# A change to a kernel

A Trainium2 kernel in raw Bass. Each change is traced through the code before it is run; then its result is given, and at the end why.

## The inputs

From the reference program:

~~~python
D_MODEL = 1024
BATCH = 1
SEQ = 256
DEPTH = 2
N_MIXERS = 2
N_RWKV_LAYERS = (DEPTH + 1) // 2
N_SB_LAYERS = DEPTH // 2
HEAD_DIM = 64
N_HEADS = D_MODEL // HEAD_DIM
D_DECAY_LORA = 64
D_AAA_LORA = 64
D_GATE_LORA = 128
N_TOKEN_SHIFT_MIX = 6
LNX_EPS = 64e-5
Q_BLOCK = 128
N_EXPERTS = 64
TOP_K = 8
D_EXPERT = D_MODEL // 4
D_SHARED = D_MODEL // 4
ROUTED_SCALE = 2.5
EXPERT_BLOCK = 128
RMS_EPS = 1e-6
N_ADA = 6
kernel_name = 'hybrid_rwkv7_stickbreak_moe_block'
_drawn_inputs = setup_inputs
def setup_inputs(seed: int = 0) -> dict:
    key = jax.random.key(seed)
    ks = iter(jax.random.split(key, 48))
    nrm = lambda shape, s: jax.random.normal(next(ks), shape, jnp.float32) * s
    D, NR, NS, L = D_MODEL, N_RWKV_LAYERS, N_SB_LAYERS, DEPTH
    E, F, FS = N_EXPERTS, D_EXPERT, D_SHARED
    inv = lambda n: float(n) ** -0.5
    return {
        'x': nrm((BATCH, SEQ, D), 1.0),
        'c': nrm((BATCH, D), 1.0),
        'ada_w': nrm((L, D, N_ADA * D), 0.5 * inv(D)),
        'ada_b': nrm((L, N_ADA * D), 0.02),
        'norm_pre_mix': 1.0 + nrm((L, D), 0.05),
        'norm_post_mix': 1.0 + nrm((L, D), 0.05),
        'norm_pre_ffn': 1.0 + nrm((L, D), 0.05),
        'norm_post_ffn': 1.0 + nrm((L, D), 0.05),
        'rwkv_mu': jax.random.uniform(next(ks), (NR, N_TOKEN_SHIFT_MIX, D), jnp.float32),
        'rwkv_w_rkv': nrm((NR, 3, D, D), inv(D)),
        'rwkv_w_w1': nrm((NR, D, D_DECAY_LORA), inv(D)),
        'rwkv_w_w2': nrm((NR, D_DECAY_LORA, D), 0.5 * inv(D_DECAY_LORA)),
        'rwkv_w0': jax.random.uniform(next(ks), (NR, D), jnp.float32, -6.0, -1.0),
        'rwkv_w_a1': nrm((NR, D, D_AAA_LORA), inv(D)),
        'rwkv_w_a2': nrm((NR, D_AAA_LORA, D), 0.5 * inv(D_AAA_LORA)),
        'rwkv_a0': nrm((NR, D), 0.1),
        'rwkv_w_g1': nrm((NR, D, D_GATE_LORA), inv(D)),
        'rwkv_w_g2': nrm((NR, D_GATE_LORA, D), inv(D_GATE_LORA)),
        'rwkv_k_k': 0.85 + nrm((NR, D), 0.05),
        'rwkv_k_a': 1.0 + nrm((NR, D), 0.05),
        'rwkv_r_k': nrm((NR, N_HEADS, HEAD_DIM), 0.1),
        'rwkv_lnx_g': 1.0 + nrm((NR, D), 0.05),
        'rwkv_lnx_b': nrm((NR, D), 0.01),
        'rwkv_w_o': nrm((NR, D, D), inv(D)),
        'sb_w_qkv': nrm((NS, D, 3 * D), inv(D)),
        'sb_w_o': nrm((NS, D, D), inv(D)),
        'moe_w_router': nrm((L, D, E), inv(D)),
        'moe_router_bias': nrm((L, E), 0.01),
        'moe_w_gate': nrm((L, E, D, F), inv(D)),
        'moe_w_up': nrm((L, E, D, F), inv(D)),
        'moe_w_down': nrm((L, E, F, D), inv(F)),
        'moe_ws_gate': nrm((L, D, FS), inv(D)),
        'moe_ws_up': nrm((L, D, FS), inv(D)),
        'moe_ws_down': nrm((L, FS, D), inv(FS)),
    }
def setup_inputs(seed=0):
    import zlib
    import numpy as np
    out = dict(_drawn_inputs(seed))
    spreads = {}
    factors = {'rwkv_lnx_b': 2.943}
    for name, (base, spread) in spreads.items():
        noise = np.random.default_rng([zlib.crc32(name.encode()), seed]).standard_normal(out[name].shape)
        drawn = base * np.exp(spread * noise) if base else spread * noise
        out[name] = __import__('jax').numpy.asarray(drawn.astype(out[name].dtype))
    for name, factor in factors.items():
        out[name] = (out[name] * factor).astype(out[name].dtype)
    return out
~~~

## The kernel

This version passes the check below. Parts that the changes do not touch are left out, as marked.

~~~python
from contextlib import ExitStack
import math
import concourse.bass as bass
from concourse import mybir
F32 = mybir.dt.float32
BF16 = mybir.dt.bfloat16
I32 = mybir.dt.int32
F32R = mybir.dt.float32r
ALU = mybir.AluOpType
ACT = mybir.ActivationFunctionType
AX = mybir.AxisListType
P = 128
STOP = 4
def hybrid_trunk(nc, a, out):
    _, S, D = a["x"].shape
    TT = S // P
    KC = D // P
    HD = a["rwkv_r_k"].shape[2]
    H = D // HD
    FC = D // P
    E = a["moe_w_gate"].shape[1]
    F = a["moe_w_gate"].shape[3]
    FK = F // P
    LW, LA, LG = a["rwkv_w_w1"].shape[2], a["rwkv_w_a1"].shape[2], a["rwkv_w_g1"].shape[2]
    NB = 512
# ... lines 26 to 37 left out
    NADA = a["ada_w"].shape[2] // NB
    assert TT == 2 and KC == 8 and HD == 64 and F == 256 and NADA == 12
    with ExitStack() as ctx:
        def sb(name, shape):
            return ctx.enter_context(nc.sbuf_tensor(name, shape, F32))
        def sem(name):
            return ctx.enter_context(nc.semaphore(name))
        PS = ctx.enter_context(nc.psum_tensor("PS", [P, 8, NB], F32))
        x = sb("x", [P, TT, D])
        mt = sb("mt", [P, 5, D])
        h = sb("h", [P, TT, D])
        hT = sb("hT", [P, KC, S + 1])
        ident = sb("ident", [P, P])
        upto = sb("upto", [P, 2, P])
        cumx = sb("cumx", [P, 2, P])
        fromj = sb("fromj", [P, P])
        ones = sb("ones", [P, P])
# ... lines 55 to 59 left out
        apart, arow = mt[:, 4, NB:2 * NB], mt[0:1, 3, :].rearrange("p (b c) -> p b c", b=2)
# ... lines 61 to 65 left out
        hs = sb("hs", [P, 4, TT * H])
# ... lines 67 to 78 left out
        with nc.sbuf_tensor("below", [P, RK * 256], F32), nc.sbuf_tensor("ypart", [P, 2, D], F32R) as ypart, nc.sbuf_tensor("pickT", [P, 2, TT, P], F32R) as pickT:
            pass
        arena = sb("arena", [P, AK * 256])
        def at(kib, *dims):
            n = 1
            for d in dims:
                n *= d
            v = arena[:, int(kib * 256):int(kib * 256) + n]
            names = "abcd"[:len(dims)]
            if len(dims) == 1:
                return v
            return v.rearrange(f"p ({' '.join(names)}) -> p {' '.join(names)}", **dict(zip(names, dims)))
        def slot(s, *dims):
            return at(24 * s, *dims)
        xs = [at(16, KC, S), at(40, KC, S)]
        xx = at(64, KC, S)
        w1w, w1a, w1g = at(72, KC, LW), at(74, KC, LA), at(76, KC, LG)
        w2w, w2a, w2g = at(80, D), at(84, D), at(88, D)
        t1 = at(92, 3, S)
        r_, k_, v_, g_, a_, sig = (at(96 + 8 * i, TT, D) for i in range(6))
        kkrow, karow, rkrow = at(144, D), at(148, D), at(152, D)
        ART = at(48, FC, TT, 2, P)
        bT, kT = at(64, FC, S), at(72, FC, S)
        tmpX, tmpY = at(80, TT, D), at(88, TT, D)
        ARB = at(80, TT * H, P)
        AAB = at(136, TT * H, P)
        AAB_end = 152
        TB = at(18, TT * H, 32)
        U = at(42, 2, NB)
        S0T = at(46, FC, HD)
        acc = at(152, 2, NB)
        DT = h[:, 0, :].rearrange("p (s t) -> p s t", s=32)
        TTi = h[:, 1, :].rearrange("p (s t) -> p s t", s=32)
        SK = [mt[:, 2 - i, :].rearrange("p (f q c) -> p f q c", f=2, q=2) for i in range(2)]
        o_ = r_
# ... lines 114 to 121 stand in the diff
            for d in dims:
                n *= d
            v = arena[:, int(kib * 256):int(kib * 256) + n // 2].bitcast(BF16)
            names = "abcd"[:len(dims)]
            return v.rearrange(f"p ({' '.join(names)}) -> p {' '.join(names)}", **dict(zip(names, dims)))
        yG = at(108, TT, D)
        diags = [at(120 if s == 0 else 146, TT, P) for s in range(STOP)]
        cols = cumx[:].rearrange("p a b -> p (a b)")[:, 0:3 * 3 * KC].rearrange("p (s n k) -> p s n k", s=3, n=3)
        cols0 = mt[:, 1, 0:3 * KC].rearrange("p (n k) -> p n k", n=3)
        hpart = [half_at(108 + 4 * i, TT, D) for i in range(3)]
        hrest = at(120, TT, D)
# ... lines 133 to 139 left out
        gsil = at(96, TT, F)
# ... lines 141 to 146 left out
        zmask = mt[:, 1, NB:NB + 384]
# ... lines 148 to 152 left out
        mod_dram = nc.dram_tensor("mod_rows", [2 * NADA, NB], F32, kind="Internal").ap()
        ring_in = [sem(f"ring_in{i}") for i in range(4)]
        ring2_in = [sem(f"ring2_in{i}") for i in range(4)]
        down_in = [[sem(f"down_in{l}_{i}") for i in range(4)] for l in range(2)]
        moe_sems = [{n: sem(f"{n}{l}") for n in ("pick_ok", "gather_mm", "xg_act", "xg_dve", "pickT_mm", "pickT_ok", "gslot_ok", "gateup_mm", "sg_ok", "hidp_ok",
                                                 "hidpT_mm", "hidT2_ok", "y_mm", "yhi_ok", "ylo_ok")} for l in range(2)]
        hb_ok = sem("hb_ok"); gpart_ok = sem("gpart_ok"); hhi_ok = sem("hhi_ok"); hmid_ok = sem("hmid_ok"); hr_ok = sem("hr_ok"); mask_ok = sem("mask_ok"); pos_mm = sem("pos_mm"); flag_ok = sem("flag_ok"); idx_mm = sem("idx_mm"); hit_ok = sem("hit_ok")
        list_mm = sem("list_mm"); list_ok = sem("list_ok")
        x_in = sem("x_in"); router_in = sem("router_in"); ccol_in = sem("ccol_in"); adab_in = sem("adab_in"); small_in = sem("small_in"); lora_in = sem("lora_in"); rows_in = sem("rows_in")
        mpre_in = sem("mpre_in"); mpost_in = sem("mpost_in"); lnx_in = sem("lnx_in")
        const_ok = sem("const_ok"); eps_ok = sem("eps_ok"); pool_step = sem("pool_step"); crep_ok = sem("crep_ok"); triA_ok = sem("triA_ok")
        ada_mm = sem("ada_mm"); ada_part = sem("ada_part"); ada_row_mm = sem("ada_row_mm"); ada_row = sem("ada_row")
        mod_stored = [sem("mod_stored0"), sem("mod_stored1")]
        y_ok = sem("y_ok"); sqy_ok = sem("sqy_ok"); gy_ok = sem("gy_ok"); ssy_ok = sem("ssy_ok"); x_tile = sem("x_tile"); ssx_ok = sem("ssx_ok"); diag_ok = sem("diag_ok")
        cols_in = [sem(f"cols_in{s}") for s in range(1, STOP)]; cols0_ok = sem("cols0_ok")
        h_ready = sem("h_ready"); h_half = sem("h_half")
        tr_mm = sem("tr_mm"); tr_act = sem("tr_act"); tr_dve = sem("tr_dve")
        xs_ready = sem("xs_ready"); lora1_mm = sem("lora1_mm"); lora1_ok = sem("lora1_ok")
        lora2_mm = sem("lora2_mm"); lora2_ok = sem("lora2_ok")
        proj_mm = sem("proj_mm"); out_mm = sem("out_mm"); proj_ok = sem("proj_ok")
        cum_mm = sem("cum_mm"); decay_ok = sem("decay_ok"); kss_ready = sem("kss_ready"); knorm_ok = sem("knorm_ok")
        xy_free = sem("xy_free"); tok_ready = sem("tok_ready")
        sb_mm = sem("sb_mm"); sb_ok = sem("sb_ok"); sk_mm = sem("sk_mm"); sk_ok = sem("sk_ok"); xo_mm = sem("xo_mm")
        ti_init = sem("ti_init"); tb_ok = sem("tb_ok")
# ... lines 177 to 183 stand in the diff
        def stored(i):
            return 16 * ((i - 4) // 2 + 1)
        x_d = a["x"].rearrange("b (t p) d -> p (b t) d", p=P)
        out_d = out.rearrange("b (t p) d -> p (b t) d", p=P)
        def tile_of(w, block):
            return w.rearrange("(p k) n -> p k n", k=KC)[:, :, block * NB:(block + 1) * NB]
        def row_on_all(v, n):
            return v.rearrange("(o n) -> o n", o=1).broadcast_to([P, n])
        ring, arrivals = [], [0] * 4
# ... lines 193 to 196 left out
        def ada_copy(s, i):
            return [(slot(s, KC, NB), tile_of(a["ada_w"][i // NADA], i % NADA))]
        def expert_copies(s, gate, up, down):
            half = KC * F
            base = slot(s, 2 * half + FK * D)
            return [(base[:, 0:half], gate.rearrange("(p k) f -> p (k f)", k=KC)),
                    (base[:, half:2 * half], up.rearrange("(p k) f -> p (k f)", k=KC)),
                    (base[:, 2 * half:], down.rearrange("(p c) d -> p (c d)", c=FK))]
        ada_at, proj_at = {}, {}
        for i, s in zip(range(4), (0, 1, 2, 0)):
            ada_at[i] = ring_item(s, ada_copy(s, i), [(ada_mm, 1)] if i == 3 else [])
        for j, s in enumerate((1, 2, 0, 1, 2, 0)):
            free = (ada_mm, (2, 3, 4)[j]) if j < 3 else (proj_mm, j - 2)
            proj_at[j] = ring_item(s, [(slot(s, KC, NB), tile_of(a["rwkv_w_rkv"][0, j // HB], j % HB))], [free])
        for i in range(4, 2 * NADA):
            s = 1 - i % 2
            free = (proj_mm, i) if i == 4 else (proj_mm, 6) if i == 5 else (ada_mm, i - 1)
            ada_at[i] = ring_item(s, ada_copy(s, i), [free])
        for j in range(HB):
            s = 1 - j
            proj_at[6 + j] = ring_item(s, [(slot(s, KC, NB), tile_of(a["rwkv_w_o"][0], j))], [(ada_mm, 23 + j)])
# ... lines 218 to 222 left out
        for j, s in enumerate(qslots):
            free = [] if j < 4 else [(proj_mm, 6 + j - 4 + 1)]
            proj_at[8 + j] = ring_item(s, [(slot(s, KC, NB), tile_of(a["sb_w_qkv"][0], j))], free)
        for j, s in enumerate((3, 0)):
            proj_at[14 + j] = ring_item(s, [(slot(s, KC, NB), tile_of(a["sb_w_o"][0], j))], [(proj_mm, 6 + 2 + j + 1)])
# ... lines 228 to 230 left out
        def _(sp):
            def run(items, arrive):
                for s, copies, free in items:
                    for sm, v in free:
                        sp.wait_ge(sm, v)
                    for dst, src in copies:
                        sp.dma_start(dst, src).then_inc(arrive[s], 16)
            def moe(layer):
                arrive = (ring_in, ring2_in)[layer]
                y_mm = moe_sems[layer]["y_mm"]
                first = 2 if layer == 0 else 1
# ... lines 242 to 248 stand in the diff
                def expert(e, s):
                    gate, up, down = expert_copies(s, a["moe_w_gate"][layer, e], a["moe_w_up"][layer, e], a["moe_w_down"][layer, e])
                    sp.dma_start(*gate).then_inc(arrive[s], 16)
                    sp.dma_start(*up).then_inc(arrive[s], 16)
                    sp.dma_start(*down).then_inc(arrive_down[s], 16)
                def expert_at_register(e, s, parts, arrived):
                    half = KC * F
                    base = slot(s, 2 * half + FK * D)
                    for lo, hi, w in ((0, half, "moe_w_gate"), (half, 2 * half, "moe_w_up"), (2 * half, 2 * half + FK * D, "moe_w_down"))[parts]:
                        src = a[w][layer].rearrange("e (p k) f -> p e (k f)", p=P)[:, bass.ds(e, 1), :]
                        sp.dma_start(base[:, lo:hi].rearrange("p (o f) -> p o f", o=1), src).then_inc(arrived[s], 16)
                def two_at_register(e, q, gateup_free, down_free):
                    sp.wait_ge(gateup_mm, gateup_free)
                    for m in range(2):
                        expert_at_register(e[m], (first + 1 + q + m) % 4, slice(0, 2), arrive)
                    sp.wait_ge(y_mm, down_free)
                    for m in range(2):
                        expert_at_register(e[m], (first + 1 + q + m) % 4, slice(2, 3), arrive_down)
# ... lines 267 to 273 stand in the diff
                sp.wait_ge(down_mm, UNITS * (layer + 1))
                expert(3, first)
                with sp.Fori(1, R0 - 1) as j:
                    for q in (0, 2):
                        two_at_register([sp.snap(j * 4 + q + m) for m in range(2)], q, j * 2 + (q // 2 - 1), j * 4 + (q - 2))
                sp.wait_ge(list_ok, layer + 1)
                end = sp.value_load(rounds[0:1, 0:1], min_val=R0, max_val=R0 + EXTRA)
                last_free = sp.value_load(rounds[0:1, 1:2], min_val=4 * R0 - 2, max_val=4 * (R0 + EXTRA) - 2)
                last_gateup_free = sp.value_load(rounds[0:1, 2:3], min_val=2 * R0 - 1, max_val=2 * (R0 + EXTRA) - 1)
                def listed(j, q):
                    return sp.value_load(lists[0:1, 0, bass.ds(j * 4 + (q + 4 - E), 1)], min_val=0, max_val=E - 1)
                with sp.Fori(R0 - 1, end) as j:
# ... lines 286 to 288 left out
                if layer == 0:
                    sp.wait_ge(y_mm, sp.snap(end * 4))
                    run(ring[ring2_start:ring2_start + 2], ring2_in)
                    sp.wait_ge(gateup_mm, sp.snap(end * 2 + 1))
                    run(ring[ring2_start + 2:ring2_start + 4], ring2_in)
            sp.dma_start(x[:], x_d).then_inc(x_in, 16)
# ... lines 295 to 297 left out
            if STOP >= 3:
                run(ring[ring2_start + 4:], ring2_in)
            if STOP >= 4:
                moe(1)
            for t in range(TT):
                sp.wait_ge(x_tile, 2 * (STOP - 1) + t + 1)
                sp.dma_start(out_d[:, t:t + 1, :], x[:, t:t + 1, :]).then_inc(x_out, 16)
            sp.wait_ge(x_out, 16 * TT)
        @block.gpsimd
        def _(pool):
            steps = [0]
            def link(ins):
                steps[0] += 1
                ins.then_inc(pool_step, 1)
                pool.wait_ge(pool_step, steps[0])
# ... lines 313 to 315 left out
            link(g.memset(ident[:], 0.0))
            for q in range(4):
                link(g.memset(sel[32 * q:32 * q + 1, :], 1.0))
            link(g.affine_select(out=ident[:], in_=ident[:], compare_op=ALU.not_equal, fill=1.0, base=0, pattern=[[-1, P]], channel_multiplier=1))
            g.affine_select(out=sel[:], in_=sel[:], compare_op=ALU.not_equal, fill=1.0, base=-BIAS0, pattern=[[-1, 2 * NADA]], channel_multiplier=1).then_inc(const_ok, 1)
            link(g.memset(ones[:], 1.0))
# ... lines 322 to 333 left out
            g.affine_select(out=fromj[:], in_=ones[:], compare_op=ALU.is_ge, fill=0.0, base=0, pattern=[[-1, P]], channel_multiplier=1).then_inc(const_ok, 1)
            pool.dma_start(mu[:], a["rwkv_mu"][0].rearrange("n (p k) -> p n k", k=KC)).then_inc(small_in, 16)
            pool.dma_start(cols0[:, 2, :], a["norm_pre_mix"][0].rearrange("(p k) -> p k", k=KC)).then_inc(mpre_in, 16)
            for dst, src in ((w1w, a["rwkv_w_w1"]), (w1a, a["rwkv_w_a1"]), (w1g, a["rwkv_w_g1"])):
                pool.dma_start(dst, src[0].rearrange("(p k) n -> p k n", k=KC)).then_inc(lora_in, 16)
# ... lines 339 to 343 left out
            for dst, n in ((kkrow, "rwkv_k_k"), (karow, "rwkv_k_a")):
                pool.dma_start(dst, row_on_all(a[n][0], D)).then_inc(rows_in, 16)
            pool.dma_start(rkrow, row_on_all(a["rwkv_r_k"][0].rearrange("h d -> (h d)"), D)).then_inc(rows_in, 16)
            def load_post(s):
# ... lines 348 to 352 left out
                pool.dma_start(mt[:, 3, :], row_on_all(flat[(off + 4) * NB:(off + 6) * NB], D)).then_inc(mpost_in, 16)
                pool.dma_start(mt[:, 4, :], row_on_all(a[gain][l], D)).then_inc(mpost_in, 16)
            pool.wait_ge(xs_ready, 1)
            pool.dma_start(mt[:, 0, :], row_on_all(a["rwkv_lnx_g"][0], D)).then_inc(lnx_in, 16)
# ... lines 357 to 360 left out
            pool.dma_start(mt[:, 1, :], row_on_all(a["rwkv_lnx_b"][0], D)).then_inc(lnx_in, 16)
# ... lines 362 to 365 left out
            for s in range(1, STOP):
                off = NADA // 2 * (s % 2) + NADA * (s // 2)
                gain = "norm_pre_mix" if s % 2 == 0 else "norm_pre_ffn"
                for n in range(2):
                    pool.dma_start(cols[:, s - 1, n, :], flat[(off + 2 * n) * NB:(off + 2 * n + 2) * NB].rearrange("(p k) -> p k", k=KC)).then_inc(cols_in[s - 1], 16)
                pool.dma_start(cols[:, s - 1, 2, :], a[gain][s // 2].rearrange("(p k) -> p k", k=KC)).then_inc(cols_in[s - 1], 16)
            for s in range(1, STOP):
                if s % 2:
                    pool.wait_ge(*((h_half, TT) if s == 1 else (h_ready, 1)))
# ... lines 375 to 379 left out
        def _(pe):
# ... lines 381 to 391 left out
            def ada_row_step(i):
                pe.wait_ge(ada_part, i + 1)
                if i < 4:
                    half = slice(64 * (i % 2), 64 * (i % 2) + 64)
# ... lines 396 to 436 left out
            def proj_tile(n, t, bank):
                s, v = proj_at[n]
                pe.wait_ge(ring2_in[s], v)
# ... lines 440 to 442 left out
            def proj(n, src, banks, free):
                s, v = proj_at[n]
                pe.wait_ge((ring_in if n < 8 else ring2_in)[s], v)
                for sm, val in free:
                    pe.wait_ge(sm, val)
                w = slot(s, KC, NB)
                for t in range(TT):
                    for k in range(KC):
                        last = mm(PS[:, banks[t], :], src(k, t), w[:, k, :], start=(k == 0), stop=(k == KC - 1))
                last.then_inc(proj_mm, 1)
            def hTsrc(k, t):
                return hT[:, k, 1 + t * P:1 + (t + 1) * P]
# ... lines 455 to 506 left out
            pe.wait_ge(proj_ok, 6)
# ... lines 508 to 606 left out
            def out_tile(n, t_set, t, j):
                sl, v = proj_at[n + j]
                pe.wait_ge((ring_in if n < 8 else ring2_in)[sl], v)
# ... lines 610 to 612 left out
                if j == HB - 1:
                    last.then_inc(y_ok, 1)
                elif t == TT - 1:
                    last.then_inc(out_mm, 1)
# ... lines 617 to 624 left out
            def moe(layer, t_set):
# ... lines 626 to 628 left out
                half = KC * F
# ... lines 630 to 661 left out
                mm(PS[0:E, 5, 1:2], mask[:, 1, :], ones[:, 0:1], start=False, stop=True, skip_group_check=True).then_inc(pos_mm, 1)
# ... lines 663 to 679 left out
                mm(PS[0:E, 6, 0:NW], ones[0:E, 0:E], efl[:, 1, :], start=False, stop=True).then_inc(idx_mm, 1)
# ... lines 681 to 684 left out
                mm(PS[0:1, 7, 2 * LIST:2 * LIST + NW], ones[0:E, 0:1], efl[:, 0, :], start=False, stop=True, skip_group_check=True).then_inc(list_mm, 1)
# ... lines 686 to 702 left out
                def combine(i, q):
                    pe.wait_ge(Q["yhi_ok"], i + 1)
                    pe.wait_ge(Q["ylo_ok"], i + 1)
                    for n in range(2):
                        for t in range(TT):
                            for b in range(HB):
                                last = mm(PS[:, 2 * t + b, :], pickT[:, q, t, :], ypart[:, n, b * NB:(b + 1) * NB], start=False, stop=False, skip_group_check=True)
                    return last
                def pair(j, q, peeled=False, final=False):
# ... lines 712 to 716 left out
                    for t in range(TT):
                        mm(PS[:, 5, t * P:(t + 1) * P], pick[q][:, t, :], ident_h, start=(t == 0), stop=(t == TT - 1), skip_group_check=True)
                        last = mm(PS[:, 5, 2 * P:2 * P + 6], pick[q][:, t, :], gpair[q][:, t, :, :].rearrange("p m n -> p (m n)"), start=False, stop=(t == TT - 1), skip_group_check=True)
# ... lines 720 to 722 left out
                    ws = [slot(s, 2, KC, F) for s in slots]
# ... lines 724 to 731 left out
                    for c in range(FK):
                        last = nc.tensor.transpose(PS[:, 5, (2 + c) * P:(3 + c) * P], hidp[:, c, :], ident[:])
# ... lines 734 to 741 left out
                    wd = [slot(s, 2 * half + FK * D)[:, 2 * half:].rearrange("p (c d) -> p c d", c=FK) for s in slots]
                    for b in range(HB):
                        for c in range(FK):
                            for m in range(2):
                                last = mm(PS[W * m:W * m + W, 6 + b, :], hidT[:, c, W * m:W * m + W], wd[m][:, c, b * NB:(b + 1) * NB], start=(c == 0), stop=(c == FK - 1))
# ... lines 747 to 754 left out
                for n, part_ok in enumerate(("yhi_ok", "ylo_ok")):
                    for b in range(HB):
                        pe.wait_ge(Q[part_ok], last_i + (1 + b))
                        for t in range(TT):
                            last = mm(PS[:, 2 * t + b, :], pickT[:, 0, t, :], ypart[:, n, b * NB:(b + 1) * NB], start=False, stop=False, skip_group_check=True)
                            if n == 1 and b == HB - 1:
                                last.then_inc(y_ok, 1)
            if STOP >= 2:
                moe(0, 6)
            if STOP >= 3:
# ... lines 765 to 769 left out
                turned_tile(7, 1)
                proj_tile(8, 1, 1).then_inc(proj_mm, 1)
                for n in range(1, 4):
                    proj(8 + n, hTsrc, (2 * (n % 2), 2 * (n % 2) + 1), [(proj_ok, 6 + n - 1)] if n >= 2 else [(x_tile, 4)])
                for n, part in ((8, 0), (9, 1)):
                    pe.wait_ge(proj_ok, 6 + 2 * (part + 1))
                    turn(n, (lambda q: lambda t, k: qkv[:, t, q * D + k * P:q * D + (k + 1) * P])(part))
                turned(9)
                pe.wait_ge(proj_ok, 10)
# ... lines 779 to 826 stand in the diff
                out_tile(14, 10, 0, 1)
                out_tile(14, 10, 1, 0)
                turn_x(11, 3, 0)
                out_tile(14, 10, 1, 1)
            if STOP >= 4:
                moe(1, 11)
        @block.scalar
        def _(act):
            fn = nc.scalar.activation
            steps = [0]
            def link(ins):
                steps[0] += 1
                ins.then_inc(act_step, 1)
                act.wait_ge(act_step, steps[0])
            def copy(out_, in_):
                return fn(out_, in_, ACT.Copy)
            def ada_part_step(i):
# ... lines 844 to 846 left out
                copy(apart[0:BIAS0], PS[0:BIAS0, 7, :]).then_inc(ada_part, 1)
            def ada_row_step(i):
# ... lines 849 to 853 left out
                copy(arow[:, i % 2, :], PS[0:1, 6, :]).then_inc(ada_row, 1)
# ... lines 855 to 861 left out
            def square_y(s, t, at_once=False):
                act.wait_ge(y_ok, 2 * s + t + 1)
                fn(h[:, t, :], PS[:, 2 * t:2 * t + 2, :], ACT.Square, accum_out=ss[:, 2 * s + 1, t:t + 1]).then_inc(sqy_ok, 1)
                act.wait_ge(sqy_ok, 2 * s + (TT - t if at_once else t + 1))
                fn(ms[:, 2 * s + 1, t:t + 1], ss[:, 2 * s + 1, t:t + 1], ACT.Sqrt, scale=1.0 / D, bias=eps[:]).then_inc(ssy_ok, 1)
            def square_x(s, t):
                act.wait_ge(*((x_tile, 2 * (s - 1) + t + 1) if s else (x_in, 16)))
                link(fn(h[:, t, :], x[:, t, :], ACT.Square, accum_out=ss[:, 2 * s, t:t + 1]))
                fn(ms[:, 2 * s, t:t + 1], ss[:, 2 * s, t:t + 1], ACT.Sqrt, scale=1.0 / D, bias=eps[:]).then_inc(ssx_ok, 1)
            def take_x(n, s, t):
                act.wait_ge(tr_mm, 4 * n + 2 * t + 1)
                for k in range(4):
                    last = fn(hT[:, k, 1 + t * P:1 + (t + 1) * P], PS[:, 4, k * P:(k + 1) * P], ACT.Identity, scale=cols[:, s - 1, 1, k:k + 1], bias=cols[:, s - 1, 0, k:k + 1])
                last.then_inc(tr_act, 1)
            def turn(n, dst, tiles=(0, 1)):
                for t in tiles:
                    act.wait_ge(tr_mm, 4 * n + 2 * t + 1)
                    copy(dst(t, 0), PS[:, 4, :].rearrange("p (k s) -> p k s", k=4)).then_inc(tr_act, 1)
# ... lines 880 to 883 left out
            def post_pre(s, t_set):
                for t in range(TT):
# ... lines 886 to 888 left out
                    fn(hpart[0][:, t, :].rearrange("p (k q) -> p k q", k=KC), by_chunk(x[:, t, :]), ACT.Copy, scale=rstd[:, 2 * (s + 1), t:t + 1]).then_inc(hhi_ok, 1)
# ... lines 890 to 900 left out
            act.dma_start(apart[BIAS0:APN], a["ada_b"].rearrange("l (n c) -> (l n) c", c=NB)).then_inc(adab_in, 16)
            act.wait_ge(ccol_in, 16)
            fn(ccol[:], ccol[:], ACT.Silu).then_inc(ccol_ok, 1)
            act.wait_ge(ccol_ok, 1)
            fn(crep[:], ccol[:].rearrange("p (k o) -> p k o", o=1).broadcast_to([P, KC, 32]), ACT.Copy).then_inc(crep_ok, 1)
# ... lines 906 to 917 left out
            for m, (dst, f1, f2, n1) in enumerate(((sig, ACT.Tanh, ACT.Sigmoid, LW), (a_, ACT.Copy, ACT.Sigmoid, LA), (g_, ACT.Sigmoid, ACT.Copy, LG))):
                act.wait_ge(lora1_mm, m + 1)
                fn(t1[0:n1, m, :], PS[0:n1, 5, 0:S], f1).then_inc(lora1_ok, 1)
                act.wait_ge(lora2_mm, m + 1)
                fn(dst.rearrange("p t (b c) -> p (t b) c", b=HB), PS[:, 0:4, :], f2).then_inc(lora2_ok, 1)
            for n in range(6):
                dst = (r_, k_, v_)[n // 2]
                b = n % 2
                if n == 5:
                    act.wait_ge(kss_ready, 1)
                    fn(hs[:, 1, :], hs[:, 0, :], ACT.Sqrt).then_inc(knorm_ok, 1)
# ... lines 929 to 931 left out
                    fn(tmpX.rearrange("p t (b c) -> p (t b) c", b=HB), sums, ACT.Exp, scale=DECAY).then_inc(decay_ok, 1)
                    fn(tmpY.rearrange("p t (b c) -> p (t b) c", b=HB), sums, ACT.Exp, scale=-DECAY).then_inc(decay_ok, 1)
                act.wait_ge(proj_mm, n + 1)
                copy(dst[:, :, b * NB:(b + 1) * NB], PS[:, 2 * b:2 * b + 2, :]).then_inc(proj_ok, 1)
                if n == 3:
                    act.wait_ge(cum_mm, 1)
                    fn(edec[:], PS[:, 5, 0:FC], ACT.Exp, scale=-DECAY).then_inc(decay_ok, 1)
            act.wait_ge(cum_mm, 3)
            fn(sig.rearrange("p t (b c) -> p (t b) c", b=HB), PS[:, 0:4, :], ACT.Exp, scale=-DECAY).then_inc(decay_ok, 1)
# ... lines 941 to 950 left out
            def head_std(t):
                act.wait_ge(lvar_ready, t + 1)
                fn(hs[:, 3, t * H:(t + 1) * H], hs[:, 2, t * H:(t + 1) * H], ACT.Sqrt).then_inc(lstd_ok, 1)
            for t in range(TT):
                for i in range(4):
# ... lines 956 to 961 left out
                    copy(acc[rows, 0, :], PS[rows, 0, :]).then_inc(acc_act, 1)
# ... lines 963 to 967 left out
                    copy(U[rows, 0, :], PS[rows, 2, :]).then_inc(u_act, 1)
# ... lines 969 to 971 left out
                copy(o_[:, t, :].rearrange("p (f q d) -> p q f d", f=FC, q=2), PS[:, 4:6, :].rearrange("p q (f d) -> p q f d", f=FC)).then_inc(o_ok, 1)
# ... lines 973 to 979 left out
            def moe(layer, s, t_set):
                act.wait_ge(hr_ok, TT * (layer + 1))
                copy(hpart[1], hrest).then_inc(hmid_ok, 1)
                act.wait_ge(log_mm, layer + 1)
                fn(rt[:, 0], PS[:, 6, 0:TT * E].rearrange("p (t e) -> p t e", t=TT), ACT.Sigmoid).then_inc(sc_ok, 1)
                for t in range(TT):
                    act.wait_ge(gu_mm, UNITS * layer + t + 1)
                    fn(gsil[:, t, :], PS[:, 2 * t, 0:F], ACT.Silu).then_inc(silu_ok, 1)
                for t in range(TT):
                    act.wait_ge(hidT_mm, UNITS * layer + t + 1)
                    copy(actT[:, t], PS[:, 6 + t, 0:F].rearrange("p (c s) -> p c s", c=FK)).then_inc(hidT_ok, 1)
                Q = moe_sems[layer]
                def take_picked(i, par):
                    act.wait_ge(Q["gather_mm"], i * 2 + 1)
                    for k in range(4):
                        last = fn(xg[par][:, k, :], PS[:, 4, k * P:(k + 1) * P], ACT.Identity, scale=cols[:, 2 * layer, 1, k:k + 1], bias=cols[:, 2 * layer, 0, k:k + 1])
                    last.then_inc(Q["xg_act"], 1)
                def y_parts(i):
                    act.wait_ge(Q["y_mm"], i * 2 + 2)
                    copy(ypart[:, 0, :].rearrange("p (b c) -> p b c", b=HB), PS[:, 6:8, :]).then_inc(Q["yhi_ok"], 1)
                def last_y_parts(i):
                    for b in range(HB):
                        act.wait_ge(Q["y_mm"], i * 2 + (1 + b))
                        copy(ypart[:, 0, b * NB:(b + 1) * NB], PS[:, 6 + b, :]).then_inc(Q["yhi_ok"], 1)
                def pair(i, par, final=False):
                    first_pair = isinstance(i, int) and i == 0
                    act.wait_ge(Q["pickT_mm"], i + 1)
                    copy(pickT[:, par], PS[:, 5, 0:TT * P].rearrange("p (t s) -> p t s", t=TT)).then_inc(Q["pickT_ok"], 1)
# ... lines 1008 to 1010 left out
                    fn(sg, PS[:, 4, 0:F], ACT.Silu).then_inc(Q["sg_ok"], 1)
                    if final:
                        fn(gsil[0:1, 0, 0:1], ident[0:1, 0:1], ACT.Sqrt)
                    act.wait_ge(Q["hidpT_mm"], i + 1)
                    copy(hidT, PS[:, 5, F:2 * F].rearrange("p (c s) -> p c s", c=FK)).then_inc(Q["hidT2_ok"], 1)
# ... lines 1016 to 1027 left out
            if STOP >= 2:
                moe(0, 1, 6)
            if STOP >= 3:
                post_pre_at_once(1, 7)
                def take_proj(n, bank):
                    act.wait_ge(proj_mm, 6 + n + 1)
                    fn(qkv[:, :, n * NB:(n + 1) * NB], PS[:, bank:bank + 2, :], ACT.Copy, scale=HD ** -0.5 if n < 2 else 1.0).then_inc(proj_ok, 1)
                for n in range(4):
                    take_proj(n, 2 * (n % 2))
# ... lines 1037 to 1063 stand in the diff
                moe(1, 3, 11)
                square_y_both(3)
        @block.vector
        def _(dve):
            V = nc.vector
            steps = [0]
            def link(ins):
                steps[0] += 1
                ins.then_inc(dve_step, 1)
                dve.wait_ge(dve_step, steps[0])
            def inverse_root(n, t):
                link(V.reciprocal(rstd[:, n, t:t + 1], ms[:, n, t:t + 1]))
            def turn_tile(n, t, dst):
                dve.wait_ge(tr_mm, 4 * n + 2 * t + 2)
                V.tensor_copy(dst(t, 1), PS[:, 5, :].rearrange("p (k s) -> p k s", k=4)).then_inc(tr_dve, 1)
            def turn(n, dst):
                for t in range(TT):
                    turn_tile(n, t, dst)
# ... lines 1082 to 1085 left out
            def post_gain(s):
                dve.wait_ge(mpost_in, 32 * (s + 1))
                link(V.tensor_tensor(mt[:, 3, :], mt[:, 3, :], mt[:, 4, :], ALU.mult))
# ... lines 1089 to 1091 left out
            def gain_y(s, t, at_once=False):
                dve.wait_ge(*((y_ok, 2 * s + 1) if at_once and t == 0 else (sqy_ok, 2 * s + (1 if at_once else t + 1))))
                V.tensor_tensor(yG[:, t, :].rearrange("p (b c) -> p b c", b=HB), PS[:, 2 * t:2 * t + 2, :], mt[:, 3, :].rearrange("p (b c) -> p b c", b=HB), ALU.mult).then_inc(gy_ok, 1)
# ... lines 1095 to 1099 left out
            def scale_x(s, t):
                dve.wait_ge(ssx_ok, 2 * s + t + 1)
                inverse_root(2 * s, t)
                V.tensor_scalar(diags[s][:, t, :], ident[:], rstd[:, 2 * s, t:t + 1], None, ALU.mult).then_inc(diag_ok, 1)
# ... lines 1104 to 1108 left out
            def post_pre(s, t_set):
                post_gain(s)
                pre_gain(s + 1)
                for t in range(TT):
# ... lines 1113 to 1117 left out
                    V.scalar_tensor_tensor(out=hrest[:, t, :].rearrange("p (k q) -> p k q", k=KC), in0=x[:, t, :].rearrange("p (q k) -> p k q", k=KC), scalar=rstd[:, 2 * (s + 1), t:t + 1],
                                           in1=hpart[0][:, t, :].rearrange("p (k q) -> p k q", k=KC), op0=ALU.mult, op1=ALU.subtract).then_inc(hr_ok, 1)
# ... lines 1120 to 1141 left out
            for k in range(4, KC):
                last = V.tensor_scalar(hT[:, k, 1:1 + S].rearrange("p (t s) -> p t s", t=TT), PS[:, 4:6, (k - 4) * P:(k - 3) * P], cols0[:, 1, k:k + 1], cols0[:, 0, k:k + 1], ALU.mult, ALU.add)
# ... lines 1144 to 1149 left out
            for m, n in enumerate((3, 4, 5, 0, 1, 2)):
                if m >= 2:
                    if m <= 4:
                        dve.wait_ge(lora1_mm, m - 1)
                    else:
                        dve.wait_ge(proj_mm, 2)
# ... lines 1156 to 1164 left out
            dve.wait_ge(proj_ok, 4)
# ... lines 1166 to 1170 left out
            V.tensor_reduce(hs[:, 0, :], heads(tmpX), AX.X, ALU.add).then_inc(kss_ready, 1)
# ... lines 1172 to 1255 left out
            for t in range(TT):
# ... lines 1257 to 1282 left out
                if t == 0:
                    dve.wait_ge(st_mm, 1)
                    V.tensor_tensor(S0T, PS[:, 2, :].rearrange("p (f d) -> p f d", f=FC), edec[:].rearrange("p (f o) -> p f o", o=1).broadcast_to([P, FC, HD]), ALU.mult).then_inc(s0_ok, 1)
# ... lines 1286 to 1295 left out
            def moe(layer, s, t_set):
                sc, biased, rest, mask, chosen, gates = (rt[:, i] for i in range(6))
                dve.wait_ge(hmid_ok, layer + 1)
                V.tensor_tensor(hpart[2], hrest, hpart[1], ALU.subtract).then_inc(hb_ok, 1)
# ... lines 1300 to 1320 left out
                for t in range(TT):
                    dve.wait_ge(silu_ok, UNITS * layer + t + 1)
                    V.tensor_tensor(actp[:, t].rearrange("p c q -> p q c"), PS[:, 2 * t, F:2 * F].rearrange("p (q c) -> p q c", c=FK),
                                    gsil[:, t, :].rearrange("p (q c) -> p q c", c=FK), ALU.mult).then_inc(hid_ok, 1)
# ... lines 1325 to 1391 left out
                def y_parts(i):
                    dve.wait_ge(Q["yhi_ok"], i + 1)
                    V.tensor_tensor(ypart[:, 1, :].rearrange("p (b c) -> p b c", b=HB), PS[:, 6:8, :], ypart[:, 0, :].bitcast(F32).rearrange("p (b c) -> p b c", b=HB), ALU.subtract).then_inc(Q["ylo_ok"], 1)
                def last_y_parts(i):
                    halves_ = [slice(b * NB, (b + 1) * NB) for b in range(HB)]
                    for b in range(HB):
                        dve.wait_ge(Q["yhi_ok"], i + (1 + b))
                        V.tensor_tensor(ypart[:, 1, halves_[b]], PS[:, 6 + b, :], ypart[:, 0, halves_[b]].bitcast(F32), ALU.subtract).then_inc(Q["ylo_ok"], 1)
# ... lines 1400 to 1432 left out
            if STOP >= 2:
                moe(0, 1, 6)
            if STOP >= 3:
                pre_gain(2)
                post_pre_at_once(1, 7)
                V.memset(zmask[:, P:2 * P], 0.0)
                V.tensor_scalar(zmask[:, 0:P], upto[:, 0, :], -1.0, 1e30, ALU.add, ALU.mult)
                link(V.tensor_scalar(zmask[:, 2 * P:384], upto[:, 0, :], -1.0, 1e30, ALU.add, ALU.mult))
                for n in (8, 9):
# ... lines 1442 to 1477 stand in the diff
                moe(1, 3, 11)
                for t in range(TT):
                    gain_y(3, t, True)
                for t in range(TT):
                    add_x(3, t, True)
_IN = ['x', 'c', 'ada_w', 'ada_b', 'norm_pre_mix', 'norm_post_mix', 'norm_pre_ffn', 'norm_post_ffn', 'rwkv_mu', 'rwkv_w_rkv',
       'rwkv_w_w1', 'rwkv_w_w2', 'rwkv_w0', 'rwkv_w_a1', 'rwkv_w_a2', 'rwkv_a0', 'rwkv_w_g1', 'rwkv_w_g2', 'rwkv_k_k',
       'rwkv_k_a', 'rwkv_r_k', 'rwkv_lnx_g', 'rwkv_lnx_b', 'rwkv_w_o', 'sb_w_qkv', 'sb_w_o', 'moe_w_router',
       'moe_router_bias', 'moe_w_gate', 'moe_w_up', 'moe_w_down', 'moe_ws_gate', 'moe_ws_up', 'moe_ws_down']
# ... lines 1487 to 1500 left out
~~~

## The check

Each version is built for the chip and then run in the instruction-level simulator with its race detector on. The run must end, and the outputs must be finite and agree with the reference within bounds. A version can fail by a data race, a semaphore race, a deadlock, NaN or inf, wrong values, a read of memory that it has not written, or a refusal by the build. The simulator fills memory that was never written with NaN and refuses most reads of bytes that still belong to an earlier tile.

## Change 1, to the kernel above

~~~diff
--- before.py
+++ after.py
@@ -114,8 +114,8 @@
         lnsq = at(48, TT, D)
         qkv = at(96, TT, 3 * D)
         qkT = at(120, 2 * FC, S)
-        zsb = [at(136, 4, 384), at(142, 4, 384), at(16, 4, 384)]
-        spb = [at(148, 4, 384), mt[:, 0:2, :].rearrange("p a b -> p (a b)")[:, 0:1536].rearrange("p (a b) -> p a b", a=4), at(88, 4, 384)]
+        zsb = [at(136, 4, 384), at(142, 4, 384), at(16, 4, 384), at(108, 4, 384)]
+        spb = [at(148, 4, 384), mt[:, 0:2, :].rearrange("p a b -> p (a b)")[:, 0:1536].rearrange("p (a b) -> p a b", a=4), at(88, 4, 384), at(96, 4, 384)]
         posm = at(107, TT, E)
         def half_at(kib, *dims):
             n = 1
@@ -177,7 +177,7 @@
         xacc_mm = sem("xacc_mm"); acc_act = sem("acc_act"); acc_dve = sem("acc_dve"); ub_mm = sem("ub_mm"); u_act = sem("u_act"); u_dve = sem("u_dve")
         o_mm = sem("o_mm"); o_ok = sem("o_ok"); st_mm = sem("st_mm"); s0_ok = sem("s0_ok")
         lvar_ready = sem("lvar_ready"); lstd_ok = sem("lstd_ok")
-        ccol_ok = sem("ccol_ok"); o_taken = sem("o_taken"); z_mm = sem("z_mm"); z_ok = sem("z_ok"); l_ok = sem("l_ok"); sp_ok = sem("sp_ok"); rc_mm = sem("rc_mm"); ez_ok = sem("ez_ok"); w_ok = sem("w_ok"); pv_mm = sem("pv_mm")
+        ccol_ok = sem("ccol_ok"); v_mm = sem("v_mm"); v_ok = sem("v_ok"); z_mm = sem("z_mm"); z_ok = sem("z_ok"); l_ok = sem("l_ok"); sp_ok = sem("sp_ok"); rc_mm = sem("rc_mm"); ez_ok = sem("ez_ok"); w_ok = sem("w_ok"); pv_mm = sem("pv_mm")
         log_mm = sem("log_mm"); sc_ok = sem("sc_ok"); gates_ok = sem("gates_ok")
         gu_mm = sem("gu_mm"); silu_ok = sem("silu_ok"); hid_ok = sem("hid_ok"); hidT_mm = sem("hidT_mm"); hidT_ok = sem("hidT_ok"); down_mm = sem("down_mm")
         dve_step = sem("dve_step"); act_step = sem("act_step"); x_out = sem("x_out")
@@ -242,7 +242,7 @@
                 if layer == 0:
                     sp.wait_ge(h_half, TT)
                 else:
-                    sp.wait_ge(proj_mm, 11)
+                    sp.wait_ge(v_mm, 2)
                 for dst, src in expert_copies(first, a["moe_ws_gate"][layer], a["moe_ws_up"][layer], a["moe_ws_down"][layer]):
                     sp.dma_start(dst, src).then_inc(arrive[first], 16)
                 gateup_mm, arrive_down = moe_sems[layer]["gateup_mm"], down_in[layer]
@@ -267,7 +267,7 @@
                 if layer == 0:
                     waits = [(proj_mm, 6), (y_ok, 2), (out_mm, 1)]
                 else:
-                    waits = [(proj_mm, 12), (out_mm, 2), (y_ok, 6)]
+                    waits = [(v_mm, 4), (out_mm, 2), (y_ok, 6)]
                 for e in range(3):
                     sp.wait_ge(*waits[e])
                     expert(e, (first + 1 + e) % 4)
@@ -779,48 +779,61 @@
                 def z_scores(g):
                     if g:
                         pe.wait_ge(z_ok, g)
-                    if g == 3:
-                        pe.wait_ge(o_taken, 1)
                     for j in range(4):
                         fc, p = 2 * g + j // 2, j % 2
                         q, k = qkT[64 * p:64 * p + 64, fc, :], qkT[64 * p:64 * p + 64, FC + fc, :]
                         mm(PS[:, j, 0:S], k[:, 0:P], q, start=True, stop=True, skip_group_check=True)
                         last = mm(PS[:, j, S:S + P], k[:, P:S], q[:, P:S], start=False, stop=True, skip_group_check=True)
                     last.then_inc(z_mm, 1)
-                def tail_sums(g):
+                def v_half(b, t):
+                    s, v = proj_at[12 + b]
+                    if t == 0:
+                        pe.wait_ge(ring2_in[s], v)
+                    if b:
+                        pe.wait_ge(v_ok, t + 1)
+                    for k in range(KC):
+                        last = mm(PS[:, 6 + t, :], hTsrc(k, t), slot(s, KC, NB)[:, k, :], start=(k == 0), stop=(k == KC - 1))
+                    last.then_inc(v_mm, 1)
+                def tail_sums(g, half):
                     pe.wait_ge(sp_ok, g + 1)
-                    pe.wait_ge(*((ez_ok, g) if g else (proj_ok, 12)))
-                    for j in range(4):
-                        mm(PS[:, 4 + j, 0:384], fromj[:], spb[g % 3][:, j, :], start=True, stop=False, skip_group_check=True)
-                        last = mm(PS[:, 4 + j, P:S], ones[:], spb[g % 3][:, j, S:384], start=False, stop=True, skip_group_check=True)
+                    if g or half:
+                        pe.wait_ge(ez_ok, 2 * g + half)
+                    for j in (2 * half, 2 * half + 1):
+                        mm(PS[:, 4 + j % 2, 0:384], fromj[:], spb[g][:, j, :], start=True, stop=False, skip_group_check=True)
+                        last = mm(PS[:, 4 + j % 2, P:S], ones[:], spb[g][:, j, S:384], start=False, stop=True, skip_group_check=True)
                     last.then_inc(rc_mm, 1)
                 def weigh_v(g):
                     pe.wait_ge(w_ok, g + 1)
-                    pe.wait_ge(z_ok, min(g + 3, 4))
-                    if g:
-                        pe.wait_ge(o_taken, g)
+                    pe.wait_ge(v_ok, 2 * (g // 2) + 2)
+                    if g == 0:
+                        pe.wait_ge(z_ok, 4)
                     for j in range(4):
                         hd = 4 * g + j
-                        w = spb[g % 3][:, j, :]
+                        w, c = spb[g][:, j, :], j * P
                         v0, v1 = (qkv[:, t, 2 * D + hd * HD:2 * D + (hd + 1) * HD] for t in range(TT))
-                        mm(PS[:, j, 384:384 + HD], w[:, 0:P], v0, start=True, stop=True, skip_group_check=True)
-                        mm(PS[:, j, 384 + HD:NB], w[:, P:2 * P], v0, start=False, stop=False, skip_group_check=True)
-                        last = mm(PS[:, j, 384 + HD:NB], w[:, 2 * P:384], v1, start=False, stop=True, skip_group_check=True)
+                        mm(PS[:, g, c:c + HD], w[:, 0:P], v0, start=(j == 0), stop=True, skip_group_check=True)
+                        mm(PS[:, g, c + HD:c + P], w[:, P:2 * P], v0, start=False, stop=False, skip_group_check=True)
+                        last = mm(PS[:, g, c + HD:c + P], w[:, 2 * P:384], v1, start=False, stop=True, skip_group_check=True)
                     last.then_inc(pv_mm, 1)
                 z_scores(0)
-                proj(12, hTsrc, (6, 7), [])
+                v_half(0, 0)
                 z_scores(1)
-                proj(13, hTsrc, (4, 5), [])
+                v_half(0, 1)
+                tail_sums(0, 0)
                 z_scores(2)
-                tail_sums(0)
-                tail_sums(1)
+                tail_sums(0, 1)
+                v_half(1, 0)
+                tail_sums(1, 0)
+                z_scores(3)
+                tail_sums(1, 1)
+                v_half(1, 1)
+                tail_sums(2, 0)
+                tail_sums(2, 1)
                 weigh_v(0)
-                z_scores(3)
-                tail_sums(2)
-                weigh_v(1)
-                tail_sums(3)
-                weigh_v(2)
-                weigh_v(3)
+                tail_sums(3, 0)
+                tail_sums(3, 1)
+                for g in range(1, 4):
+                    weigh_v(g)
                 pe.wait_ge(h_ready, 1)
                 turn(10, hsrc)
                 out_tile(14, 10, 0, 0)
@@ -1037,27 +1050,30 @@
                 for n in (8, 9):
                     turn(n, (lambda o: lambda t, b: qkT[:, o + 4 * b:o + 4 * b + 4, t * P:(t + 1) * P])((n - 8) * FC))
                 def log_part(g):
-                    b = spb[g % 3]
+                    b = spb[g]
                     act.wait_ge(z_ok, g + 1)
-                    if g == 3:
-                        act.wait_ge(pv_mm, 1)
-                    link(fn(b, zsb[g % 3], ACT.Abs))
+                    link(fn(b, zsb[g], ACT.Abs))
                     link(fn(b, b, ACT.Exp, scale=-1.0))
                     fn(b, b, ACT.Ln, bias=1.0).then_inc(l_ok, 1)
                 def weights(g):
-                    act.wait_ge(ez_ok, g + 1)
-                    fn(spb[g % 3], zsb[g % 3], ACT.Exp).then_inc(w_ok, 1)
+                    act.wait_ge(ez_ok, 2 * g + 2)
+                    fn(spb[g], zsb[g], ACT.Exp).then_inc(w_ok, 1)
+                def take_v(b, t):
+                    act.wait_ge(v_mm, 2 * b + t + 1)
+                    copy(qkv[:, t, 2 * D + b * NB:2 * D + (b + 1) * NB], PS[:, 6 + t, :]).then_inc(v_ok, 1)
                 log_part(0)
-                take_proj(4, 6)
+                take_v(0, 0)
                 log_part(1)
-                take_proj(5, 4)
+                take_v(0, 1)
                 weights(0)
                 log_part(2)
+                take_v(1, 0)
+                log_part(3)
                 weights(1)
-                log_part(3)
+                take_v(1, 1)
                 weights(2)
                 weights(3)
-                fn(gsil[0:1, 0, 0:1], ident[0:1, 0:1], ACT.Sqrt)
+                fn(hs[0:1, 0, 0:1], ident[0:1, 0:1], ACT.Sqrt)
                 turn(10, hdst)
                 post_pre(2, 11)
             if STOP >= 4:
@@ -1442,36 +1458,39 @@
                     turn(n, (lambda o: lambda t, b: qkT[:, o + 4 * b:o + 4 * b + 4, t * P:(t + 1) * P])((n - 8) * FC))
                 def take_z(g):
                     dve.wait_ge(z_mm, g + 1)
-                    if g == 3:
-                        dve.wait_ge(w_ok, 1)
-                    V.tensor_tensor(zsb[g % 3], PS[:, 0:4, 0:384], zmask.rearrange("p (o c) -> p o c", o=1).broadcast_to([P, 4, 384]), ALU.add).then_inc(z_ok, 1)
+                    V.tensor_tensor(zsb[g], PS[:, 0:4, 0:384], zmask.rearrange("p (o c) -> p o c", o=1).broadcast_to([P, 4, 384]), ALU.add).then_inc(z_ok, 1)
                 def softplus(g):
                     dve.wait_ge(l_ok, g + 1)
-                    V.scalar_tensor_tensor(out=spb[g % 3], in0=zsb[g % 3], scalar=0.0, in1=spb[g % 3], op0=ALU.max, op1=ALU.add).then_inc(sp_ok, 1)
-                def log_weights(g):
-                    dve.wait_ge(rc_mm, g + 1)
-                    V.tensor_tensor(zsb[g % 3], zsb[g % 3], PS[:, 4:8, 0:384], ALU.subtract).then_inc(ez_ok, 1)
+                    V.scalar_tensor_tensor(out=spb[g], in0=zsb[g], scalar=0.0, in1=spb[g], op0=ALU.max, op1=ALU.add).then_inc(sp_ok, 1)
+                def log_weights(g, half):
+                    dve.wait_ge(rc_mm, 2 * g + half + 1)
+                    z = zsb[g][:, 2 * half:2 * half + 2, :]
+                    V.tensor_tensor(z, z, PS[:, 4:6, 0:384], ALU.subtract).then_inc(ez_ok, 1)
                 def take_o(g):
                     dve.wait_ge(pv_mm, g + 1)
                     for t in range(TT):
                         dst = h[:, t, :].rearrange("p (k j q) -> p j q k", k=KC, j=H)[:, 4 * g:4 * g + 4]
-                        last = V.tensor_copy(dst, PS[:, 0:4, 384 + t * HD:384 + (t + 1) * HD].rearrange("p j (q k) -> p j q k", k=KC))
-                    last.then_inc(o_taken if g < 3 else h_ready, 1)
+                        last = V.tensor_copy(dst, PS[:, g, :].rearrange("p (j t q k) -> p t j q k", j=4, t=TT, k=KC)[:, t])
+                    if g == 3:
+                        last.then_inc(h_ready, 1)
                 for g in range(2):
                     take_z(g)
                     softplus(g)
+                log_weights(0, 0)
                 take_z(2)
-                log_weights(0)
-                log_weights(1)
+                log_weights(0, 1)
+                log_weights(1, 0)
+                take_z(3)
+                log_weights(1, 1)
                 softplus(2)
+                softplus(3)
+                log_weights(2, 0)
+                log_weights(2, 1)
                 take_o(0)
-                take_z(3)
-                log_weights(2)
-                softplus(3)
-                take_o(1)
-                log_weights(3)
-                take_o(2)
-                take_o(3)
+                log_weights(3, 0)
+                log_weights(3, 1)
+                for g in range(1, 4):
+                    take_o(g)
                 turn(10, hdst)
                 post_pre(2, 11)
             if STOP >= 4:
~~~

### Trace

1. Hunks in order.
 - `zsb[3]` at 108 KiB and `spb[3]` at 96 KiB are added.
 - Semaphore `o_taken` goes; `v_mm` and `v_ok` come.
 - SP's MoE layer 1 waits move from `proj_mm` 11 and 12 to `v_mm` 2 and 4.
 - PE: `v_half` (banks 6, 7), `tail_sums` by halves (banks 4, 5), `weigh_v(g)` in bank g, new order.
 - ACT: `take_v`, `spb[g]`, new order, dummy Sqrt into `hs`.
 - DVE: `log_weights` by halves, `take_o` from bank g, new order.

2. Do the new buffers hit live data? Each is 4·384·4 = 6144 B, 6 KiB. `qkv` is at 96 with 12 KiB per t: t=0 has q 96–100, k 100–104, v 104–108; t=1 has q 108–112, k 112–116, v 116–120. `spb[3]` covers 96–102 and `zsb[3]` covers 108–114, so both lie over q and k and clear of v. The last readers of q and k are the PE transposes of `turn(8..9)`. `zsb[3]` is written after `dve.wait_ge(z_mm, g + 1)` = 4, and `spb[3]` after `z_ok` 4. The Trainium skill's TensorE page says matmuls complete in program order, so `z_mm` 4 covers those transposes. ACT's writes of q and k are covered by `pe.wait_ge(proj_ok, 10)` ahead of the scores. `qkT` is 120–136, `zsb[0]` 136–142: disjoint.

3. What later reuses 96–102 and 108–114? `gsil` is at 96, and the old dummy Sqrt would have written it while PE reads `spb[3]`; the diff moves that write to `hs`. `yG` and `hpart[0]` at 108 come in `post_pre(2)`; `yG` is multiplied from PSUM after `y_ok`, which follows `h_ready`, which follows `weigh_v(3)` and `w_ok` 4. `hpart[0]` is written by ACT after its own wait for `y_ok`, which follows `w_ok` 4 of its `weights(3)` read in the same way. The dummy write into `hs[0:1, 0, 0:1]` lands on a statistic of the RWKV phase, whose printed readers are long finished. Uses of `hs` in left-out lines cannot be checked.

4. Are the projection counts still met? `proj_mm` now ends at 10: 6 from r, k, v, then 7 to 10 from blocks 8 to 11. Ring waits ask for 7 and 8 (`6 + j - 4 + 1`, j = 4, 5) and 9 and 10 (`6 + 2 + j + 1`), all reached. `proj_ok` ends at 10, and the printed wait for 12 is gone. SP's `v_mm` 2 means both t of block 12 are done, the old meaning of `proj_mm` 11; `v_mm` 4 replaces 12 likewise. `qslots` is left out, but each slot is released by the same block as before.

5. `v_half` in detail. (0,0) writes bank 6, (0,1) bank 7, (1,0) bank 6 after `v_ok` 1, (1,1) bank 7 after `v_ok` 2. `take_v(b,t)` waits `v_mm` 2b+t+1 and copies bank 6+t to columns 2048+512b, width 512, ending at 3072 for b=1. The t=1 call skips the weight wait, but t=0 on the same queue made it. Bank reuse is guarded.

6. `tail_sums` in banks 4 and 5. Half 0 uses j = 0, 1; half 1 uses j = 2, 3; `j % 2` gives banks 4, 5. Before each call but the first PE waits `ez_ok` 2g+half: (0,1) 1, (1,0) 2, (3,1) 7, so the previous subtraction has read the banks. Before the first, the banks held `turn(9)` output; `sp_ok` 1 requires DVE past its turn copies and, through `l_ok`, ACT past its own. `log_weights(g, half)` waits `rc_mm` 2g+half+1, and `zsb[g][:, 2h:2h+2, :]` matches the heads. One PSUM input on VectorE, in place with equal patterns: legal.

7. Does packing four heads into bank g keep the written bits right? Head 0's first matmul has `start=(j == 0)`, clearing the bits of the 2 KiB bank. At j=0, columns 0:64 are written; 64:128 find clear bits and overwrite, then accumulate the v1 term. At j=3, c = 384: columns 384:448 find clear bits and overwrite; 448:512 overwrite, then add. No later start touches bank g until `take_o`. That is the first idiom of the skill's PSUM page, with disjoint columns.

8. Bank g previously held scores. `weigh_v(0)` waits `z_ok` 4, after which no score read remains, and calls 1 to 3 follow it. `take_o(g)` reads bank g while PE is in later banks or in 4 and 5; out tiles follow `h_ready`. `v_ok` 2 for g = 0, 1 covers heads 0–7 (columns 0:512), and 4 for g = 2, 3 covers 8–15.

9. `take_o` shape: 512 = j 4 · t 2 · q 8 · k 8; column j·128 + t·64 + q·8 + k is exactly where `weigh_v` placed it, and `[:, t]` leaves p j q k like `dst`. Correct.

10. Could the three queues lock? Early: z0; `z_ok` 1; log0; softplus0; v00, z1; `z_ok` 2; v01; log1; softplus1; `rc_mm` 1; `ez_ok` 1; z2; `z_ok` 3. Middle: ts01 gives `ez_ok` 2; ACT does take_v(0,1), weights(0), log2; PE does v10, ts10 (`rc_mm` 3), z3 after `z_ok` 3; DVE reaches `ez_ok` 3, `z_ok` 4, then `rc_mm` 4 gives `ez_ok` 4. ACT does take_v(1,0), log3 (`l_ok` 4), weights(1); DVE softplus 2 and 3. Last: v11, ts20, ts21 bring `ez_ok` 6; weigh_v(0) needs `w_ok` 1, `v_ok` 2, `z_ok` 4, all there; DVE `take_o(0)`; ts30 and ts31 bring `ez_ok` 8; weights(3) gives `w_ok` 4; weigh_v 1 to 3; `h_ready`. Every wait is reached.

11. Overwrites by `weights(g)`: `ez_ok` 2g+2 means both tail halves were read from `spb[g]` and softplus is finished; only then does ACT write Exp there. `log_weights` rewrites `zsb[g]` only after `l_ok`, past ACT's Abs read. The removed `w_ok`, `pv_mm` and `o_taken` waits guarded three-way rotation and shared banks, both gone. Each changed semaphore has one incrementing engine. One net semaphore is added.

12. Forecast: no fault found. The riskiest access is the DVE write of `zsb[3]` over q and k of `qkv`, closed by `dve.wait_ge(z_mm, g + 1)` behind PE's transposes. Residual risk sits in left-out users of `hs` and of 96–102 KiB. A pass is expected.

Verdict before the run: it passes the check (chance of passing: 90 in 100).

### Result

The version passed the check. It also gave the right result on a Trainium2 chip.

## Why change 1 passed

A near version failed with a data race:

~~~text
RaceCondition: Single-core race (core 0)
WRITE(arena) without proper synchronization with prior op WRITE(arena) which is Activation instruction #457, but this WRITE is only synchronized with Activation instructions through #453.
Prior Instruction I-4221 : ACT Activation wait:S[ez_ok]>=8 out=[dt.float32@arena_set+24576:[[39936, 128], [1, 1536]]] in=[dt.float32@arena_set+27648:[[39936, 128], [1, 1536]], 0, 1, 0] func=ActivationFunctionType.Exp  update:S[w_ok]++1
Current Instruction I-4222 : ACT Activation out=[dt.float32@arena_set+24576:[[39936, 1], [1, 1]]] in=[dt.float32@ident_set:[[128, 1], [1, 1]], 0, 1, 0] func=ActivationFunctionType.Sqrt 
~~~

From that version to this one:

~~~diff
--- before.py
+++ after.py
@@ -243,5 +243,5 @@
                     sp.wait_ge(h_half, TT)
                 else:
-                    sp.wait_ge(proj_mm, 11)
+                    sp.wait_ge(v_mm, 2)
                 for dst, src in expert_copies(first, a["moe_ws_gate"][layer], a["moe_ws_up"][layer], a["moe_ws_down"][layer]):
                     sp.dma_start(dst, src).then_inc(arrive[first], 16)
@@ -268,5 +268,5 @@
                     waits = [(proj_mm, 6), (y_ok, 2), (out_mm, 1)]
                 else:
-                    waits = [(proj_mm, 12), (out_mm, 2), (y_ok, 6)]
+                    waits = [(v_mm, 4), (out_mm, 2), (y_ok, 6)]
                 for e in range(3):
                     sp.wait_ge(*waits[e])
@@ -795,7 +795,4 @@
                         last = mm(PS[:, 6 + t, :], hTsrc(k, t), slot(s, KC, NB)[:, k, :], start=(k == 0), stop=(k == KC - 1))
                     last.then_inc(v_mm, 1)
-                    if t:
-                        pe.wait_ge(v_mm, 2 * b + 2)
-                        pe.sem_inc(proj_mm, 1)
                 def tail_sums(g, half):
                     pe.wait_ge(sp_ok, g + 1)
@@ -1077,5 +1074,5 @@
                 weights(2)
                 weights(3)
-                fn(gsil[0:1, 0, 0:1], ident[0:1, 0:1], ACT.Sqrt)
+                fn(hs[0:1, 0, 0:1], ident[0:1, 0:1], ACT.Sqrt)
                 turn(10, hdst)
                 post_pre(2, 11)
~~~

The easiest place to break is the new `spb[3]`, `at(96, 4, 384)`: it starts where `gsil = at(96, TT, F)` starts, 96·256 = 24576 words into the arena. The passing version sends the throwaway Sqrt to `hs[0:1, 0, 0:1]`, a separate tensor whose printed users belong to the RWKV phase.

The near version kept `fn(gsil[0:1, 0, 0:1], ident[0:1, 0:1], ACT.Sqrt)`. The message pairs it (I-4222, one element at 24576) with I-4221, which waits `ez_ok` >= 8, reads 27648 = 108·256 and writes 24576: that is `weights(3)`, writing `spb[3]`. The two writes follow each other on ACT with no wait between them. The other lines that differ change which semaphore SP waits on for blocks 12 and 13 and take out PE's own `v_mm` wait and its `proj_mm` increment, and the message names none of them. The message supplies the rule: program order on ACT does not order two writes to the same bytes. The Trainium skill's VectorE page reports a related hazard: a read right after a write on the same engine, with no semaphore between them, was measured to return stale data. The throwaway result would also have landed in a weight that `weigh_v(3)` reads; no run shows that effect.

Before the change the same Sqrt was harmless there: `spb[g % 3]` never lay at 96 KiB, and the q columns there had been transposed long before, ordered through `z_mm` and `z_ok`.

Otherwise each group has its own buffers, so the rotation waits could go, and `start=(j == 0)` keeps four heads in one bank.

The trace in hindsight. Step 3 decided it: it saw that `gsil` shares 96 KiB with `spb[3]` and that the diff moves the write to `hs`. It named the PE read as the victim, whereas the message names ACT's own Exp write; the unordered PE read is a further likely conflict, not run. Recounted: `proj_mm` ends at 10, `v_mm` and `v_ok` at 4, `ez_ok` and `rc_mm` at 8, and head columns reach 384 + 128 = 512. Step 3's open users of `hs` and step 4's left-out `qslots` rested on unprinted lines; the pass settles them for the simulator, and the separate chip run gave the right result.

To carry over. When a change puts a new buffer over an old scratch address, check every small throwaway write to that scratch name, including one on the same engine right after the buffer's own write.
